# A change to a kernel

A Trainium2 kernel in raw Bass. Each change is traced through the code before it is run; then its result is given, and at the end why.

## The inputs

From the reference program:

~~~python
D_MODEL = 1024
BATCH = 1
SEQ = 256
DEPTH = 1
M_HEADS = 4
M_HEAD_DIM = D_MODEL // (2 * M_HEADS)
M_CHUNK = 64
CONV_W = 4
A_HEADS = 8
A_KV_GROUPS = 2
A_HPG = A_HEADS // A_KV_GROUPS
A_HEAD_DIM = D_MODEL // (2 * A_HEADS)
CMP_BLOCK = 32
CMP_STRIDE = 16
SEL_BLOCK = 64
SEL_TOP_N = 16
WINDOW = 512
Q_BLOCK = 128
FORCED_BONUS = 1e3
NUM_BUCKETS = 32
MAX_DISTANCE = 128
N_EXPERTS = 32
TOP_K = 4
D_EXPERT = D_MODEL
SWIGLU_LIMIT = 7.0
SWIGLU_ALPHA = 1.702
EXPERT_ROWS = 128
EPS = 1e-6
D_MIX = M_HEADS * M_HEAD_DIM + A_HEADS * A_HEAD_DIM
SPLIT_SIZES = (
    M_HEADS * M_HEAD_DIM,
    M_HEADS * M_HEAD_DIM,
    M_HEADS * M_HEAD_DIM,
    M_HEADS * M_HEAD_DIM,
    M_HEADS,
    M_HEADS,
    A_HEADS * A_HEAD_DIM,
    A_KV_GROUPS * A_HEAD_DIM,
    A_KV_GROUPS * A_HEAD_DIM,
    A_KV_GROUPS * A_HEAD_DIM,
    A_KV_GROUPS * A_HEAD_DIM,
    A_KV_GROUPS * A_HEAD_DIM,
    A_KV_GROUPS * A_HEAD_DIM,
    A_HEADS * 3,
)
D_IN = sum(SPLIT_SIZES)
DEPTH_2 = 2
def setup_inputs(seed=0):
    out = dict(first_inputs(seed))
    for name, value in second_inputs(seed + 1).items():
        if name != "x":
            out[name + "_2"] = value
    return out
def setup_inputs(seed=0):
    import zlib
    import numpy as np
    out = dict(_drawn_inputs(seed))
    spreads = {}
    factors = {'g_post_ffn': 3.16,
     'pos_cmp_k': 8.0,
     'b_router': 3.717,
     'b_up': 8.0,
     'b_down': 8.0,
     'q_norm_g_2': 8.0,
     'k_norm_g_2': 7.055,
     'lambda_q1_2': 3.279,
     'subln_g_2': 4.251,
     'b_rg_2': 8.0,
     'b_ig_2': 8.0,
     'rec_norm_g_2': 3.858,
     'norm_ffn_g_2': 3.72}
    for name, (base, spread) in spreads.items():
        noise = np.random.default_rng([zlib.crc32(name.encode()), seed]).standard_normal(out[name].shape)
        drawn = base * np.exp(spread * noise) if base else spread * noise
        out[name] = __import__('jax').numpy.asarray(drawn.astype(out[name].dtype))
    for name, factor in factors.items():
        out[name] = (out[name] * factor).astype(out[name].dtype)
    return out
~~~

## The kernel

This version passes the check below. Parts that the changes do not touch are left out, as marked.

~~~python
import math
from contextlib import ExitStack
import numpy as np
import concourse.bass as bass
from concourse import mybir
F32 = mybir.dt.float32
I32 = mybir.dt.int32
ALU = mybir.AluOpType
ACT = mybir.ActivationFunctionType
AX_X = mybir.AxisListType.X
P = 128
D = 1024
CHUNKS = D // P
S = 256
TT = S // P
# ... lines 16 to 20 left out
AH, AG, AD = 8, 2, 64
# ... lines 22 to 26 left out
E = 32
# ... lines 28 to 41 left out
SLOTS, SLOT = 13, 2048
EARLY_SLOTS = 8
EXPERT_SLABS = 12
LAYER_SLABS = 52
VECTOR_STEPS = 46
CONST_COLS = dict(ident=128, flip=128, causal=128, before=128, pick=512, iota=2 * CAP, halves=128,
# ... lines 48 to 56 left out
    half = BUCKETS // 2
# ... lines 58 to 61 left out
def constants():
# ... lines 63 to 68 left out
    put("ident", (i == j).astype(np.float32))
    put("flip", (i + j == P - 1).astype(np.float32))
    put("causal", (i <= j).astype(np.float32))
    put("before", (i < j).astype(np.float32))
# ... lines 73 to 102 left out
def rows_at(rows, base):
    out, at = {}, 0
    for name, n in rows.items():
# ... lines 106 to 129 left out
EARLY_AT = {k: n for n, k in enumerate(EARLY)}
N_EARLY = len(EARLY)
W_IN_COLS = [0, 256, 512, 768, C_KC, C_QA, C_QA + 256, C_KS, C_KW, 1024, 1280, 1536, 1792]
USED_EXPERTS = EXPERT_SLABS * E
USED_BLOCK2 = USED_EXPERTS + 1
def filled_before(slot):
    return sum(1 for n in range(N_EARLY) if n % EARLY_SLOTS == slot)
SEMS = """consts_in params_in x_in bias_rows_in small_in slab_used
params_turned params_ready x_turned residual_ready trel_made trel_out trel_copied bias_read
# ... lines 139 to 145 left out
var_ready y_var n2_var n2_sq n2_summed h2_turned h2_rows routed logits_ready logit_exp_in logit_exp gates_ready
placed listed list_turned table_ready biases_in gates_turned gates_t steps_v steps_a ada_used cmp_w_in rows_copied c_in c_turned params2_in params2_turned lam_in lam_exp lam_made lru_log""".split()
# ... lines 148 to 168 left out
def build(nc, x, c, w_ada, b_ada, g_pre_mix, g_post_mix, g_pre_ffn, g_post_ffn, w_in, b_gates, conv_qk,
          w_cmp_k, w_cmp_v, pos_cmp_k, pos_cmp_v, rel_bias, w_out, w_router, b_router, w_up, b_up,
          w_down, b_down, meta_tokens_2, norm_mix_g_2, w_in_2, q_norm_g_2, k_norm_g_2, lambda_q1_2,
# ... lines 172 to 180 left out
    with ExitStack() as ctx:
        def sb(name, shape, dt=F32, stack=ctx):
            return stack.enter_context(nc.sbuf_tensor(name, shape, dt))
        s = {n: ctx.enter_context(nc.semaphore(n)) for n in SEMS}
        slot_in = [ctx.enter_context(nc.semaphore(f"slot_in{i}")) for i in range(SLOTS)]
        pb = [ctx.enter_context(nc.psum_tensor(f"bank{i}", [P, 512], F32)) for i in range(8)]
        ring = sb("ring", [P, SLOTS, SLOT])
        cst = sb("cst", [P, cwidth])
        C = {n: cst[:, a:a + w] for n, (a, w) in cat.items()}
# ... lines 190 to 217 left out
        xin = yT[:].rearrange("p k n -> p (k n)")[:, 0:TT * D].rearrange("p (t d) -> p t d", t=TT)
# ... lines 219 to 222 left out
        spare = ring[:, EARLY_SLOTS:SLOTS, :].rearrange("p a n -> p (a n)")
        spare_at = [0]
        def in_spare(n):
            a = spare_at[0]
            spare_at[0] += n
            assert spare_at[0] <= (SLOTS - EARLY_SLOTS) * SLOT
# ... lines 229 to 231 left out
        ZC = in_spare(8 * (3 + S)).rearrange("p (k n) -> p k n", k=8)
# ... lines 233 to 262 left out
        PT = two_of(idle_h, 768, 384)
# ... lines 264 to 276 left out
        h2 = b2("h2_rows_sb", [P, TT, D])
        bup = b2("b_up_sb", [E, 2 * D])
        bdn = b2("b_down_sb", [E, D])
# ... lines 280 to 294 left out
        gl = b2("glu", [P, 512]); ln = b2("lin", [P, 512]); sg = b2("sig", [P, 512]); act_e = b2("act_e", [P, 512])
# ... lines 296 to 309 left out
        def slab(slot, k, n):
            return ring[:, slot, 0:k * n].rearrange("p (k n) -> p k n", k=k)
# ... lines 312 to 314 left out
        N_PARAM, N_PARAM2, N_SMALL = 6 + 4, 11, 3 + 2 + 4
        def sync_block1(sp):
            sp.dma_start(CR[:], c[0].rearrange("(r p) -> r p", p=P)).then_inc(s["c_in"], 16)
            at_ident = cat["ident"][0]
            sp.dma_start(cst[:, at_ident:at_ident + P], consts[:, at_ident:at_ident + P]).then_inc(s["c_in"], 16)
            sp.dma_start(xin[:], x[0].rearrange("(t p) d -> p t d", p=P)).then_inc(s["x_in"], 16)
            sp.dma_start(metain[:], meta_tokens_2).then_inc(s["x_in"], 16)
            rows = dict(b_ada=b_ada[0].rearrange("(r p) -> r p", p=P), g_pre_mix=g_pre_mix[0].rearrange("(r p) -> r p", p=P),
# ... lines 323 to 325 left out
            for name, src in rows.items():
                a = r1[name]
                sp.dma_start(PR1[a:a + ROWS1[name], :], src).then_inc(s["params_in"], 16)
            for a, src in ((0, pos_cmp_k), (CMP_BLOCK, pos_cmp_v)):
                for half in (0, AD):
                    sp.dma_start(POSR[a:a + CMP_BLOCK, half:half + AD], src[0]).then_inc(s["params_in"], 16)
            sp.dma_start(rbx[0:BUCKETS, :], rel_bias).then_inc(s["bias_rows_in"], 16)
            for n, (kind, j) in enumerate(EARLY):
                if n == 1:
                    sp.dma_start(cst[:, at_ident + P:cwidth], consts[:, at_ident + P:cwidth]).then_inc(s["consts_in"], 16)
                if n >= EARLY_SLOTS:
                    sp.wait_ge(*early_used(n - EARLY_SLOTS))
                sp.dma_start(slab(n % EARLY_SLOTS, CHUNKS, 256), slab_src(kind, j)).then_inc(slot_in[n % EARLY_SLOTS], 16)
        def scalar_loads(act):
# ... lines 340 to 343 left out
            rows = dict(norm_mix_g_2=flat(norm_mix_g_2), norm_ffn_g_2=flat(norm_ffn_g_2),
# ... lines 345 to 347 left out
            for name, src in rows.items():
                a = r2[name] - n1
                act.dma_start(PR2[a:a + ROWS2[name], :], src).then_inc(s["params2_in"], 16)
            for name, src in (("q_norm_g_2", q_norm_g_2), ("k_norm_g_2", k_norm_g_2)):
                a = r2[name] - n1
                act.dma_start(PR2[a:a + L2, :].rearrange("l (two d) -> l two d", two=2), spread(src, 2)).then_inc(s["params2_in"], 16)
            act.dma_start(wr[:], w_router[0].rearrange("(k p) n -> p k n", p=P)).then_inc(s["small_in"], 16)
            act.dma_start(brr[:], b_router).then_inc(s["small_in"], 16)
            for i, (dst, src) in enumerate(((LQ, lambda_q1_2), (LK, lambda_k1_2), (LQ, lambda_q2_2), (LK, lambda_k2_2))):
                act.dma_start(dst[2 * (i // 2):2 * (i // 2) + 2, :], src).then_inc(s["small_in"], 16)
        def gpsimd_block1(pool):
# ... lines 359 to 361 left out
            pool.memset(mean_d[:], 1.0 / D).then_inc(s["const_ready"], 1)
# ... lines 363 to 366 left out
            pool.wait_ge(s["consts_in"], 16)
# ... lines 368 to 371 left out
        def scalar_block1(act):
# ... lines 373 to 380 left out
            for t in range(TT):
                for half in range(2):
                    act.activation(xT[:, 4 * half:4 * half + 4, META + P * t:META + P * t + P],
                                   pb[2 * t + half][:].rearrange("p (k n) -> p k n", k=4), ACT.Copy)
            act.activation(xT[:, :, 0:META], pb[5][:, 0:CHUNKS * META].rearrange("p (k n) -> p k n", k=CHUNKS), ACT.Copy)\
# ... lines 386 to 388 left out
            act.activation(TR, pb[5][0:AH, 0:384], ACT.Copy).then_inc(s["trel_copied"], 1)
            act.wait_ge(s["trel_copied"], 1)
            act.dma_start(trel.ap(), TR).then_inc(s["trel_out"], 16)
            act.wait_ge(s["trel_out"], 16)
            skewed = bass.AP(trel, 0, [[1, P], [384, AH], [1, S]])
            act.dma_start(GB[:], skewed).then_inc(s["bias_read"], 16)
            for dst, src in ((WCK, w_cmp_k), (WCV, w_cmp_v)):
                for half in (0, AD):
                    act.dma_start(dst[half:half + AD, :, :], src[0].rearrange("l d e -> d l e")).then_inc(s["cmp_w_in"], 16)
            act.wait_ge(s["bias_turned"], 1)
            for b in range(4):
                ins = act.activation(BQ[:, 2 * b:2 * b + 2, :], pb[b][:].rearrange("p (h n) -> p h n", h=2), ACT.Copy)
# ... lines 401 to 416 left out
            for j in range(4):
# ... lines 418 to 420 left out
                act.activation(ZC[:, 2 * j:2 * j + 2, 3:3 + S], pair(2 + j), ACT.Copy).then_inc(s["z_out"], 1)
            z_wait(6)
            act.activation(KCV[:], pair(6), ACT.Copy).then_inc(s["z_out"], 1)
            conv_sigmoid(0)
            z_wait(7)
            act.activation(QT[:, 0:2, :], pair(7), ACT.Copy, scale=AD ** -0.5).then_inc(s["z_out"], 1)
            z_wait(8)
            act.activation(QT[:, 2:4, :], pair(8), ACT.Copy, scale=AD ** -0.5).then_inc(s["z_out"], 1)
            conv_sigmoid(1)
            for br in range(2):
                z_wait(9 + br)
                bank = pb[(9 + br) % 4]
                for g in range(AG):
                    for half in range(2):
                        act.activation(KD[AD * half:AD * half + AD, 2 * br + g, :], bank[AD * g:AD * g + AD, 0:S], ACT.Copy)
                act.activation(VS[:, br, :, :], bank[:, S:2 * S].rearrange("p (t n) -> p t n", t=2), ACT.Copy)\
# ... lines 437 to 439 left out
            for g in range(AG):
                for half in range(2):
                    act.activation(KC[AD * half:AD * half + AD, g, :], pb[5 + g][0:AD, 0:NCMP], ACT.Copy)
                ins = act.activation(VC[:, g, :], pb[5 + g][0:NCMP, 32:32 + AD], ACT.Copy)
            ins.then_inc(s["cmp_out"], 1)
            for j in range(2):
                z_wait(11 + j)
                act.activation(VM[:, :, 256 * j:256 * j + 256], pair(11 + j), ACT.Copy).then_inc(s["z_out"], 1)
# ... lines 448 to 460 left out
            act.wait_ge(s["cmp_turned"], 1)
            for b in range(4):
                ins = act.activation(PTC[:, 2 * b:2 * b + 2, :], pb[b][0:NCMP, :].rearrange("p (h n) -> p h n", h=2), ACT.Copy)
            ins.then_inc(s["cmp_pt"], 1)
            def unit_exp(u):
                act.wait_ge(s["max_ready"], u + 1)
                if u >= 3:
                    act.wait_ge(s["p_turned"], u - 2)
                bank = pb[SCORE_BANKS[u % 4]]
                act.activation(PR[:, u % 3, 0:P], bank[:, 0:P], ACT.Exp, bias=NM[:, u, 0:1], accum_out=SM[:, u, 0:1])
                act.activation(PR[:, u % 3, P:384], bank[:, P:384], ACT.Exp, bias=NM[:, u, 1:2], accum_out=SM[:, u, 1:2])\
                   .then_inc(s["prob_ready"], 1)
            def unit_copy(u):
                act.wait_ge(s["p_turned"], u + 1)
                if u >= 2:
                    act.wait_ge(s["pv_made"], u - 1)
                act.activation(PT[:, u % 2, :], pb[2 + u % 2][:, 0:384], ACT.Copy).then_inc(s["pt_ready"], 1)
                if u % 4 == 3 and u > 3:
                    heads_out(u // 4 - 1)
            def heads_out(c):
                act.wait_ge(s["pv_made"], 4 * c + 4)
                act.activation(yv[:, 4 + c, :], pb[4 + c % 2][:, 0:S], ACT.Copy).then_inc(s["ya_ready"], 1)
            for u in range(17):
                if u < 16:
                    unit_exp(u)
                if u >= 1:
                    unit_copy(u - 1)
            heads_out(3)
            act.wait_ge(s["ym_ready"], 4)
            act.wait_ge(s["pv_made"], 16)
            act.dma_start(bup[:], b_up[0]).then_inc(s["biases_in"], 16)
            act.dma_start(bdn[:], b_down[0]).then_inc(s["biases_in"], 16)
            for j in range(4):
                act.wait_ge(s["y_made"], j + 1)
                act.activation(hv[:, 2 * j:2 * j + 2, :], pb[j][:].rearrange("p (k n) -> p k n", k=2), ACT.Copy).then_inc(s["y_out"], 1)
            root("y_summed", pb[4], "y_var")
# ... lines 497 to 503 stand in the diff
            act.activation(lam_sum[:, 1:2], lam_sum[:, 0:1], ACT.Exp).then_inc(s["lam_exp"], 1)
            st(act.activation(lru_c[:, 1, :], lru_c[:, 0, :], ACT.Exp))
            act.activation(lru_c[:, 2, :], lru_c[:, 1, :], ACT.Ln, bias=ones[:, 0:1]).then_inc(s["lru_log"], 1)
            act.wait_ge(s["gates_turned"], 1)
            act.activation(gtT[:], pb[5][0:E, 0:S], ACT.Copy).then_inc(s["gates_t"], 1)
        def vector_block1(dve):
            st = Steps(dve, s["steps_v"])
            tt, ts, stt = dve.tensor_tensor, dve.tensor_scalar, dve.scalar_tensor_tensor
            pc = lambda name, n: PC[:, r1[name]:r1[name] + n]
            def modulation_rows(p):
                dve.wait_ge(s["ada_used"], 2 * p + 2)
                dve.tensor_copy(MR[:, p % 2, :], pb[mod_bank(p)][:]).then_inc(s["rows_copied"], 1)
            dve.wait_ge(s["c_sig"], 1)
            tt(sc[:], sc[:], pb[4][:, 448:448 + CHUNKS], ALU.mult).then_inc(s["c_silu"], 1)
            dve.wait_ge(s["residual_ready"], 1)
            tt(sqv, xv, xv, ALU.mult).then_inc(s["sq_ready"], 1)
            dve.wait_ge(s["var_ready"], 1)
            dve.reciprocal(rstd[:, 0:S], rstd[:, 0:S]).then_inc(s["rstd_ready"], 1)
            modulation_rows(0)
            dve.wait_ge(s["params_turned"], 1)
            dve.tensor_copy(PC[:, 0:n1], pb[4][:, 0:n1])
            dve.tensor_copy(PC[:, pos_at:n_cols], pb[4][:, n1:n1 + 64]).then_inc(s["params_ready"], 1)
            modulation_rows(1)
            dve.wait_ge(s["rstd_ready"], 1)
            st(tt(sqv, xv, spread(rstd[:, 0:S], CHUNKS), ALU.mult))
            dve.wait_ge(s["cmp_bias_made"], 1)
            dve.tensor_copy(CB[:], pb[0][:, 0:240]).then_inc(s["cmp_bias_ready"], 1)
            modulation_rows(2)
            modulation_rows(3)
            dve.wait_ge(s["params_ready"], 1)
            dve.wait_ge(s["trel_out"], 16)
            dve.wait_ge(s["ada_made"], 1)
            st(tt(mod[:, 0:16], pb[4][:, MOD_AT:MOD_AT + 16], PC[:, 0:16], ALU.add))
            st(stt(A1[:], mod[:, 8:16], 1.0, pc("g_pre_mix", CHUNKS), ALU.add, ALU.mult))
            for k in range(CHUNKS):
                ts(hv[:, k, :], sqv[:, k, :], A1[:, k:k + 1], mod[:, k:k + 1], ALU.mult, ALU.add).then_inc(s["h_ready"], 1)
            def conv(j):
                dve.wait_ge(s["z_out"], 3 + j)
                cw = lambda w, ch: PC[:, r1["conv_qk"] + 8 * w + ch:r1["conv_qk"] + 8 * w + ch + 1]
                for w in (3, 2, 1, 0):
                    for ch in (2 * j, 2 * j + 1):
                        src = ZC[:, ch, w:w + S]
                        if w == 3:
                            ins = ts(CV[:, ch, :], src, cw(w, ch), None, ALU.mult)
                        else:
                            ins = stt(CV[:, ch, :], src, cw(w, ch), CV[:, ch, :], ALU.mult, ALU.add)
# ... lines 550 to 758 left out
        def tensor_block1(pe):
            mm, tp = pe.matmul, pe.transpose
            ident = C["ident"]
            def arrive(n):
                pe.wait_ge(slot_in[n % EARLY_SLOTS], 16 * (n // EARLY_SLOTS + 1))
                return slab(n % EARLY_SLOTS, CHUNKS, 256)
# ... lines 765 to 783 left out
            pe.wait_ge(s["c_in"], 32)
            tp(pb[4][:, 448:448 + CHUNKS], CR[:], ident[0:CHUNKS, 0:CHUNKS]).then_inc(s["c_turned"], 1)
            pe.wait_ge(s["x_in"], 32)
            for t in range(TT):
                for k in range(CHUNKS):
                    tp(pb[2 * t + k // 4][:, P * (k % 4):P * (k % 4) + P], xin[:, t, P * k:P * k + P], ident)
            for k in range(CHUNKS):
                ins = tp(pb[5][:, META * k:META * k + META], metain[:, P * k:P * k + P], ident[0:META, 0:META])
# ... lines 792 to 799 left out
            pe.wait_ge(s["params_in"], 16 * N_PARAM)
            tp(pb[4][:, 0:n1], PR1[:], ident[0:n1, 0:n1])
            tp(pb[4][:, n1:n1 + 64], POSR[:], ident[0:64, 0:64]).then_inc(s["params_turned"], 1)
            pe.wait_ge(s["bias_rows_in"], 16)
            pe.wait_ge(s["consts_in"], 16)
# ... lines 805 to 809 left out
            for t in range(TT):
                for i in range(NCMP):
                    a = P * t - CMP_STRIDE * i + 224
                    dst = pb[0][:, 0:240].rearrange("p (par q hh i) -> p par q hh i", par=2, q=2, hh=4)[:, :, t, :, i]
                    ins = mm(dst, C["fwd"][0:nb, a:a + P], by_par, start=True, stop=True)
# ... lines 815 to 823 left out
            pe.wait_ge(s["bias_read"], 16)
# ... lines 825 to 831 left out
            def columns(dst, w, first=False):
                for k in range(CHUNKS):
                    if first:
                        pe.wait_ge(s["h_ready"], k + 1)
                    ins = mm(dst, w(k), hv[:, k, :], start=(k == 0), stop=(k == CHUNKS - 1))
                return ins
            def rows(dst, w, t):
                for k in range(CHUNKS):
                    ins = mm(dst, hv[:, k, P * t:P * t + P], w(k), start=(k == 0), stop=(k == CHUNKS - 1))
# ... lines 841 to 843 left out
            columns(unit(0)[0:MH, 0:S], lambda k: wg[:, k, 0:4], first=True)
            columns(pb[0][0:MH, S:2 * S], lambda k: wg[:, k, 4:8]).then_inc(s["z_made"], 1)
            for t in range(TT):
                ins = rows(unit(1)[:, 24 * t:24 * t + 24], lambda k: wga[:, k, :], t)
# ... lines 848 to 863 left out
            for br in range(2):
# ... lines 865 to 867 left out
                for t in range(TT):
                    ins = rows(bank[:, S + P * t:S + P * t + P], lambda k: w[:, k, P:2 * P], t)
# ... lines 870 to 872 left out
            pe.wait_ge(s["cmp_w_in"], 16 * 4)
# ... lines 874 to 883 left out
            for j in range(2):
                w = arrive(EARLY_AT["w_in", 9 + j])
                bank = unit(11 + j)
                for t in range(TT):
                    ins = rows(bank[:, S * t:S * t + S], lambda k: w[:, k, :], t)
# ... lines 889 to 897 left out
            tp(pb[5][:, 0:n2], PR2[:], ident[0:n2, 0:n2]).then_inc(s["params2_turned"], 1)
# ... lines 899 to 901 left out
            for t in range(TT):
                ins = tp(pb[6][:, MH * t:MH * t + MH], GW[:, 5, P * t:P * t + P], ident[0:MH, 0:MH])
# ... lines 904 to 941 left out
            for h in range(AH):
                for t in range(TT):
                    ins = tp(pb[h // 2][0:NCMP, S * (h % 2) + P * t:S * (h % 2) + P * t + P], CL[:, 8 * (h % 2) + 4 * t + h // 2, :], ident)
            ins.then_inc(s["cmp_turned"], 1)
            def scores(u):
# ... lines 947 to 950 left out
                mm(bank[:, 0:P], ident, BQ[:, h, P:S], start=True, stop=False)
                mm(bank[:, 0:P], QT[half(h), h // 2, 0:P], key[:, 0:P], start=False, stop=True)
                mm(bank[:, P:384], ident, BQ[:, h, :], start=True, stop=False)
                mm(bank[:, P:384], QT[half(h), h // 2, P:S], key, start=False, stop=True).then_inc(s["scored"], 1)
            def turn(u):
# ... lines 956 to 958 left out
                for b in range(3):
                    ins = tp(pb[2 + u % 2][:, P * b:P * b + P], PR[:, u % 3, P * b:P * b + P], ident)
                ins.then_inc(s["p_turned"], 1)
            def values(u):
# ... lines 963 to 967 left out
                dst, p, v = pb[4 + c % 2][half(h), :], PT[:, u % 2, :], slice(AD * g, AD * g + AD)
                mm(dst[:, 0:S], VS[:, br, 0, v], p[:, 0:S], start=(br == 0), stop=False)
                ins = mm(dst[:, P:S], VS[:, br, 1, v], p[:, S:384], start=False, stop=False)
                if br:
                    ins = mm(dst[:, 0:S], VC[:, g, :], PTC[:, h, :], start=False, stop=True)
# ... lines 973 to 993 left out
                    for k in range(CHUNKS):
                        ins = mm(pb[j][:, S * m:S * m + S], w[:, k, P * m:P * m + P], yv[:, k, :], start=(k == 0), stop=(k == CHUNKS - 1))
                ins.then_inc(s["y_made"], 1)
                if j >= 2:
                    y_mean(j - 2)
            y_mean(2)
            y_mean(3).then_inc(s["y_summed"], 1)
            for k in range(CHUNKS):
                pe.wait_ge(s["n2_sq"], k + 1)
                ins = mm(pb[5][:, 0:S], mean_d[:], sqv[:, k, :], start=(k == 0), stop=(k == CHUNKS - 1))
            ins.then_inc(s["n2_summed"], 1)
            for t in range(TT):
                for k in range(CHUNKS):
                    if t == 0:
                        pe.wait_ge(s["h2_ready"], k + 1)
                    mm(pb[6][:, E * t:E * t + E], hv[:, k, P * t:P * t + P], wr[:, k, :], start=(k == 0), stop=False)
                ins = mm(pb[6][:, E * t:E * t + E], ones[0:1, :], brr[:], start=False, stop=True)
            ins.then_inc(s["routed"], 1)
            for b in range(4):
                for i in range(4):
                    k = 4 * (b % 2) + i
                    ins = tp(pb[b][:, P * i:P * i + P], hv[:, k, P * (b // 2):P * (b // 2) + P], ident)
                ins.then_inc(s["h2_turned"], 1)
            pe.wait_ge(s["logits_ready"], 1)
            m0, m1 = RW[:, 5, 0, :], RW[:, 5, 1, :]
            mm(pb[7][:, 0:E], C["before"], m0, start=True, stop=True)
            mm(pb[7][:, E:2 * E], ones[:], m0, start=True, stop=False)
            mm(pb[7][:, E:2 * E], C["before"], m1, start=False, stop=True)
            mm(pb[7][:, 2 * E:3 * E], ones[:], m0, start=True, stop=False)
            mm(pb[7][:, 2 * E:3 * E], ones[:], m1, start=False, stop=True).then_inc(s["placed"], 1)
            pe.wait_ge(s["lam_exp"], 1)
            mm(pb[4][:, 0:2], lam_sum[:, 1:2].broadcast_to([4, P]), C["pair"][0:4, :], start=True, stop=True).then_inc(s["lam_made"], 1)
            pe.wait_ge(s["listed"], 1)
            tp(pb[6][0:1, 256:256 + ITEMS + 1], pickc[0:ITEMS + 1, :], ident[0:ITEMS + 1, 0:ITEMS + 1]).then_inc(s["list_turned"], 1)
            for t in range(TT):
                ins = tp(pb[5][0:E, P * t:P * t + P], gx[:, t, 0:E], ident)
# ... lines 1030 to 1044 stand in the diff
                    sp.wait_ge(*early_used(max(n for n in range(N_EARLY) if n % EARLY_SLOTS == j)))
# ... lines 1046 to 1072 stand in the diff
            used_sem, used_base = used
            def gather(i):
                pe.wait_ge(q["sel_ready"], i + 1)
                for k in range(CHUNKS):
                    for t in range(TT):
                        ins = mm(bankG[:, CAP * k:CAP * k + CAP], h2[:, t, P * k:P * k + P], psel[:, t, :], start=(t == 0), stop=(t == 1))
                ins.then_inc(q["gathered"], 1)
            def scatter(i, done):
                pe.wait_ge(q["y_rows"], i + 1)
                pe.wait_ge(q["pg_rows"], i + 1)
                for k in range(4):
                    for half in range(2):
                        bank = pb[4 + 2 * half + k // 2]
                        r = slice(CAP * half, CAP * half + CAP)
                        ins = mm(bank[:, S * (k % 2):S * (k % 2) + S], ye[r, P * k:P * k + P], pgt[r, :],
                                 start=False, stop=False, skip_group_check=True)
                ins.then_inc(done, 1)
            gather(0)
            with pe.Fori(0, count) as i:
                pe.wait_ge(q["hot_ready"], i + 1)
                pe.wait_ge(q["u_free"], i + 1)
                for b, bank in enumerate((bankU0, bankU1)):
                    for half in range(2):
                        a = D * b + 512 * half
                        ins = mm(bank[CAP * half:CAP * half + CAP, :], hot[:], bup[:, a:a + 512], start=True, stop=False)
# ... lines 1098 to 1104 stand in the diff
                            ins = mm(bank[CAP * half:CAP * half + CAP, :], xe[:, k, :], ring[:, k, a:a + 512], start=False, stop=(k == CHUNKS - 1))
                    ins.then_inc(used_sem, 1)
                pe.wait_ge(q["pg_rows"], i + 1)
                gather(i + 1)
                scatter(i, q["scattered"])
                pe.wait_ge(q["pg_ready"], i + 1)
                pe.wait_ge(q["x_rows"], i + 2)
                for t in range(TT):
                    ins = tp(bankG[:, P * t:P * t + P], pg[:, t, :], ident)
# ... lines 1114 to 1125 stand in the diff
                        ins = mm(bankY[CAP * half:CAP * half + CAP, :], rows_, w[:, 512 * half:512 * half + 512], start=(k == 0), stop=(k == CHUNKS - 1))
                    if k % 2:
                        ins.then_inc(used_sem, 1)
            scatter(count, q["acc_done"])
        def tensor_experts(pe):
            pe.wait_ge(s["gates_t"], 1)
            pe.wait_ge(s["table_ready"], 1)
            pe.wait_ge(s["biases_in"], 32)
            pe.wait_ge(s["h2_rows"], 4)
# ... lines 1135 to 1145 stand in the diff
            act.activation(xe[:], bankG[:].rearrange("p (k n) -> p k n", k=CHUNKS), ACT.Copy).then_inc(q["x_rows"], 1)
            with act.Fori(0, count) as i:
                act.wait_ge(q["u_free"], i + 2)
                act.activation(sg[:], gl[:], ACT.Sigmoid, scale=ALPHA).then_inc(q["sig_ready"], 1)
                act.wait_ge(q["gathered"], i + 2)
                act.activation(xe[:], bankG[:].rearrange("p (k n) -> p k n", k=CHUNKS), ACT.Copy).then_inc(q["x_rows"], 1)
                act.wait_ge(q["pg_turned"], i + 2)
                act.wait_ge(q["scattered"], i + 1)
                act.activation(pgt[:], bankG[:, 0:S], ACT.Copy).then_inc(q["pg_rows"], 1)
                act.wait_ge(used_sem, used_base + EXPERT_SLABS * i + EXPERT_SLABS)
                act.activation(ye[:], bankY[:], ACT.Copy).then_inc(q["y_rows"], 1)
            act.wait_ge(q["acc_done"], 1)
        def scalar_experts(act):
            scalar_pass(act, q1, used1, E)
            n = act.value_load(table[0:1, 2, 0:1], min_val=0, max_val=ITEMS)
            with act.If(n > 0):
                scalar_pass(act, q2, used2, n)
        def vector_pass(dve, q, used, count, place, expert):
            ts = dve.tensor_scalar
            used_sem, used_base = used
            def select(j):
                for t in range(TT):
                    ins = ts(psel[:, t, :], C["iota"][:, 0:CAP], pmx[:, t, bass.ds(j, 1)], None, ALU.is_equal)
                ins.then_inc(q["sel_ready"], 1)
            def one_hot(e):
                dve.tensor_copy(hot[:], cst[0:E, bass.ds(cat["ident"][0] + e, 1)].broadcast_to([E, CAP])).then_inc(q["hot_ready"], 1)
            dve.memset(ye[:], 0.0).then_inc(q["y_rows"], 1)
            dve.memset(pgt[:], 0.0).then_inc(q["pg_rows"], 1)
            dve.sem_inc(q["u_free"], 1)
            dve.sem_inc(q["pg_turned"], 1)
            select(place(0))
            one_hot(expert(0))
            with dve.Fori(0, count) as i:
                dve.wait_ge(q["gathered"], i + 1)
                select(place(i + 1))
                dve.wait_ge(q["bias_used"], i + 1)
# ... lines 1182 to 1187 left out
                dve.wait_ge(used_sem, used_base + EXPERT_SLABS * i + 8)
# ... lines 1189 to 1194 left out
                dve.tensor_tensor(act_e[:], ln[:], sg[:], ALU.mult).then_inc(q["act_ready"], 1)
                dve.wait_ge(q["act_turned"], i + 1)
                dve.tensor_copy(actT[:], bankY[:].rearrange("p (c n) -> p c n", c=4)).then_inc(q["act_t"], 1)
            dve.wait_ge(q["acc_done"], 1)
        def vector_experts(dve):
            dve.wait_ge(s["table_ready"], 1)
            dve.wait_ge(s["gates_ready"], 1)
            vector_pass(dve, q1, used1, E, lambda i: i, lambda i: i)
            n = dve.value_load(table[0:1, 2, 0:1], min_val=0, max_val=ITEMS)
            with dve.If(n > 0):
                vector_pass(dve, q2, used2, n,
# ... lines 1206 to 1221 left out
        XR = flat_fa[:, 0:4 * (T2 + 3)].rearrange("p (k n) -> p k n", k=4)
        FSv = flat_fa[:, 0:4 * T2].rearrange("p (k n) -> p k n", k=4)
        part = lambda i: flat_fa[:, 1100 + 4 * T2 * i:1100 + 4 * T2 * (i + 1)].rearrange("p (k n) -> p k n", k=4)
        XC, GT, RG, IG = (part(i) for i in range(4))
        ATL = flat_fa[:, 1100 + 16 * T2:1484 + 16 * T2]
        outb = QK[:].rearrange("p k n -> p (k n)")[:, 0:TT * D].rearrange("p (t d) -> p t d", t=TT)
# ... lines 1228 to 1230 left out
        t2 = {n: (s[v[0]] if v else ctx.enter_context(nc.semaphore(n))) for n, v in AGAIN.items()}
# ... lines 1232 to 1238 left out
            if i < 14:
                return 8, 256, w_out_2[l, :, 256 * (i - 10):256 * (i - 10) + 256]
            if i < 36:
                a = 256 * ((i - 14) // 2) + FF * ((i - 14) % 2)
                return 8, 256, w_gu_2[l, :, a:a + 256]
            m, half = (i - 36) // 2, (i - 36) % 2
            return 11, P, w_down_2[l, 11 * P * half:11 * P * half + 11 * P, P * m:P * m + P]
        def sync_block2(sp):
            with sp.Fori(0, L2) as l:
                for i in range(LAYER_SLABS):
                    if i == 6:
                        sp.wait_ge(q1["acc_done"], 1)
                        sp.wait_ge(*at("gates_made", 4 * l))
                        for r, src in enumerate((w_rg_2, w_ig_2)):
                            for half in range(2):
                                sp.dma_start(WG[HD2 * half:HD2 * half + HD2, r, :, :],
                                             src[l].rearrange("(a two) d e -> two d a e", two=2)[half]).then_inc(t2["gate_w_in"], 16)
                    sp.wait_ge(s["slab_used"], USED_BLOCK2 + LAYER_SLABS * l + i - SLOTS + 1)
                    k, n, src = layer_slab(l, i)
                    sp.dma_start(slab(i % SLOTS, k, n), src.rearrange("(k p) n -> p k n", p=P)).then_inc(slot_in[i % SLOTS], 16)
            sp.wait_ge(*at("rows_out", 4))
            sp.dma_start(out[0].rearrange("(t p) d -> p t d", p=P), outb).then_inc(t2["stored"], 16)
            sp.wait_ge(t2["stored"], 16)
        def tensor_block2(pe):
            mm, tp, ident = pe.matmul, pe.transpose, C["ident"]
            for k in range(CHUNKS):
                pe.wait_ge(*at("m_sq", k // 2 + 1))
                ins = mm(pb[0][:, 0:S], ones[:], sq[:, k, 0:S], start=(k == 0), stop=(k == CHUNKS - 1))
            ins.then_inc(t2["m_summed"], 1)
            def mean_part(k, sem, count, done):
                pe.wait_ge(*at(sem, count))
                ins = mm(pb[4][:, 0:T2], ones[:], sq[:, k, :], start=(k == 0), stop=(k == CHUNKS - 1), skip_group_check=True)
                if k == CHUNKS - 1:
                    ins.then_inc(t2[done], 1)
            for k in range(CHUNKS):
# ... lines 1274 to 1280 stand in the diff
                    for k in range(CHUNKS):
                        if made:
                            pe.wait_ge(*at(made, 8 * l + k + 1))
                        ins = mm(bank[:, 0:T2], w[:, k, P * m:P * m + P], src[:, k, :], start=(k == 0), stop=(k == CHUNKS - 1))
                    return ins
                def unit(u):
                    if u >= 4:
                        pe.wait_ge(*at("z2_out", 20 * l + u - 3))
                    return pb[u % 4]
                def units(i, u):
                    w = arrive(i)
                    for m in range(2):
                        ins = chunk(unit(u + m), w, m, hT, "n_h" if u + m == 0 else None)
                        if m == 0:
                            ins.then_inc(t2["z2_made"], 1)
                    ins.then_inc(s["slab_used"], 1)
                    mm(pb[7][:, 511:512], mean_d[:], ones[:, 0:1], start=True, stop=True).then_inc(t2["z2_made"], 1)
                for i in range(4):
                    units(i, 2 * i)
                for r in range(2):
                    pe.wait_ge(*at("qk_sq", 2 * l + r + 1))
                    if r == 1:
                        pe.wait_ge(*at("qk_root", 8 * l + 4))
                    for k in range(4):
                        ins = mm(pb[4 + k][:, 0:T2], C["halves"], sq[:, 4 * r + k, :], start=True, stop=True)
                        ins.then_inc(t2["qk_mean"], 1)
                for j in range(2):
                    w = arrive(4 + j)
                    bank = unit(8 + 2 * j)
                    for t in range(2):
                        for k in range(CHUNKS):
                            ins = mm(bank[:, 256 * t:256 * t + 256], hT[:, k, P * t:P * t + P], w[:, k, :], start=(k == 0), stop=(k == CHUNKS - 1))
                    ins.then_inc(t2["z2_made"], 1)
                    bank = unit(9 + 2 * j)
                    for k in range(CHUNKS):
                        ins = mm(bank[0:META, 0:256], hT[:, k, 2 * P:T2], w[:, k, :], start=(k == 0), stop=(k == CHUNKS - 1))
                    ins.then_inc(s["slab_used"], 1)
# ... lines 1318 to 1325 left out
                for i in range(6, 10):
# ... lines 1327 to 1332 left out
                    ins.then_inc(s["slab_used"], 1)
# ... lines 1334 to 1336 left out
                def scores(h):
                    if h >= 2:
                        pe.wait_ge(*at("prob2", 4 * l + h - 1))
                    for c in range(2):
# ... lines 1341 to 1343 left out
                        mm(bank[:, 0:P], ident, C["future"], start=False, stop=False, skip_group_check=True)
                        mm(bank[:, P:384], QK[r, h, P:2 * P], QK[r, 4 + h, 0:2 * P], start=False, stop=False, skip_group_check=True)
                        ins = mm(bank[:, 256:384], ident, C["future"], start=False, stop=True, skip_group_check=True)
                    ins.then_inc(t2["scored2"], 1)
                def turn(h):
# ... lines 1349 to 1351 left out
                    for b in range(3):
                        ins = tp(pb[2][:, P * b:P * b + P], PB[:, h % 2, 0, P * b:P * b + P], ident)
# ... lines 1354 to 1368 left out
                for c in range(2):
# ... lines 1370 to 1373 left out
                    mm(pb[6 + c][:, TAIL:T2], ident, C["future_tail"], start=False, stop=True, skip_group_check=True)\
# ... lines 1375 to 1391 left out
                for b in range(3):
                    n = min(P, T2 - P * b)
                    ins = tp(pb[2][0:n, P * b:P * b + P], PL[:, 0, P * b:P * b + n], ident)
# ... lines 1395 to 1414 left out
                for i in range(10, 14):
# ... lines 1416 to 1423 left out
                    ins.then_inc(s["slab_used"], 1)
# ... lines 1425 to 1430 left out
                for j in range(NF // 2):
                    if j >= 2:
                        pe.wait_ge(*at("gu_out", 11 * l + j - 1))
                    for r in range(2):
# ... lines 1435 to 1437 left out
                        ins.then_inc(s["slab_used"], 1)
                    mm(pb[4 * (j % 2) + 3][:, 511:512], mean_d[:], ones[:, 0:1], start=True, stop=True).then_inc(t2["gu_made"], 1)
                pe.wait_ge(*at("gu_out", 11 * l + 11))
                for m in range(CHUNKS):
                    if m >= 4:
                        pe.wait_ge(*at("down_added", 8 * l + m - 3))
                    for half in range(2):
# ... lines 1445 to 1448 left out
                        ins.then_inc(s["slab_used"], 1)
# ... lines 1450 to 1454 left out
            for b in range(4):
                for i in range(4):
                    k = 4 * (b % 2) + i
                    a = META + P * (b // 2)
                    ins = tp(pb[b][:, P * i:P * i + P], xT[:, k, a:a + P], ident)
                ins.then_inc(t2["x_out"], 1)
        def scalar_block2(act):
            def root(dst, src, scale):
                return act.activation(dst, src, ACT.Sqrt, bias=eps[:], scale=scale)
            for b in range(4):
                act.activation(yv[:, 2 * b:2 * b + 2, :], pb[4 + b][:].rearrange("p (k n) -> p k n", k=2), ACT.Copy).then_inc(t2["m_y"], 1)
            act.wait_ge(*at("m_summed", 1))
            root(rstd[:, 0:S], pb[0][:, 0:S], 1.0 / D).then_inc(t2["m_root"], 1)
            with act.Fori(0, L2) as l:
                act.wait_ge(*at("n_summed", l + 1))
                root(rstd[:], pb[4][:, 0:T2], 1.0 / D).then_inc(t2["n_root"], 1)
                for u in range(8):
                    act.wait_ge(*at("z2_made", 20 * l + u + 1))
                    act.activation(QK[:, u, :], pb[u % 4][:, 0:T2], ACT.Copy).then_inc(t2["z2_out"], 1)
# ... lines 1474 to 1476 left out
                for j in range(2):
                    act.wait_ge(*at("z2_made", 20 * l + 9 + 2 * j))
                    act.activation(V2[:, 0:2, 256 * j:256 * j + 256], pb[2 * j][:].rearrange("p (t n) -> p t n", t=2), ACT.Copy)\
                       .then_inc(t2["z2_out"], 1)
                    act.wait_ge(*at("z2_made", 20 * l + 10 + 2 * j))
                    act.activation(V2[0:META, 2, 256 * j:256 * j + 256], pb[1 + 2 * j][0:META, 0:256], ACT.Copy)\
                       .then_inc(t2["z2_out"], 1)
                for u in range(12, 20):
                    act.wait_ge(*at("z2_made", 20 * l + u + 1))
                    dst = XR[:, u - 12, 3:3 + T2] if u < 16 else GT[:, u - 16, :]
                    act.activation(dst, pb[u % 4][:, 0:T2], ACT.Copy).then_inc(t2["z2_out"], 1)
# ... lines 1488 to 1509 left out
                act.activation(ATL[:, 0:2 * P], pb[2][:, 0:2 * P], ACT.Copy)
                act.activation(ATL[0:META, 2 * P:384], pb[2][0:META, 2 * P:384], ACT.Copy).then_inc(t2["tail_t"], 1)
                exps(1)
                for h in range(H2):
# ... lines 1514 to 1516 left out
                    act.activation(AT[:, h % 2, :], pb[2][:, 0:384], ACT.Copy).then_inc(t2["at2"], 1)
# ... lines 1518 to 1521 left out
                    act.activation(yT[:, h, :], bank, ACT.Copy)
# ... lines 1523 to 1539 left out
                root(rstd[:], pb[4][:, 0:T2], 1.0 / D).then_inc(t2["f_root"], 1)
# ... lines 1541 to 1547 left out
            for b in range(4):
                act.wait_ge(*at("x_out", b + 1))
                act.activation(outb[:, b // 2, 512 * (b % 2):512 * (b % 2) + 512], pb[b][:], ACT.Copy).then_inc(t2["rows_out"], 1)
        def vector_block2(dve):
# ... lines 1552 to 1569 left out
            first = st.n
            with dve.Fori(0, L2) as l:
                st = Steps(dve, t2["steps2"], first + VECTOR_STEPS * l)
# ... lines 1573 to 1599 left out
                for w in (3, 2, 1, 0):
                    for c in range(4):
                        src = XR[:, c, w:w + T2]
                        cw = col("conv_w_2", 16 * l + 4 * w + c)
                        if w == 3:
                            ins = ts(XC[:, c, :], src, cw, col("conv_b_2", 4 * l + c), ALU.mult, ALU.add)
                        else:
                            ins = stt(XC[:, c, :], src, cw, XC[:, c, :], ALU.mult, ALU.add)
# ... lines 1608 to 1714 left out
        block = ctx.enter_context(nc.Block())
# ... lines 1716 to 1739 left out
_INS = ['x', 'c', 'w_ada', 'b_ada', 'g_pre_mix', 'g_post_mix', 'g_pre_ffn', 'g_post_ffn', 'w_in', 'b_gates', 'conv_qk',
        'w_cmp_k', 'w_cmp_v', 'pos_cmp_k', 'pos_cmp_v', 'rel_bias', 'w_out', 'w_router', 'b_router', 'w_up', 'b_up',
        'w_down', 'b_down', 'meta_tokens_2', 'norm_mix_g_2', 'w_in_2', 'q_norm_g_2', 'k_norm_g_2', 'lambda_q1_2',
        'lambda_k1_2', 'lambda_q2_2', 'lambda_k2_2', 'subln_g_2', 'conv_w_2', 'conv_b_2', 'w_rg_2', 'b_rg_2',
        'w_ig_2', 'b_ig_2', 'lru_L_2', 'rec_norm_g_2', 'w_out_2', 'norm_ffn_g_2', 'w_gu_2', 'w_down_2']
_OUTS = [((1, S, D), 'float32')]
def kernel(**inputs):
# ... lines 1747 to 1756 left out
    for i, (shape, dtype) in enumerate(_OUTS):
# ... lines 1758 to 1763 left out
~~~

## The check

Each version is built for the chip and then run in the instruction-level simulator with its race detector on. The run must end, and the outputs must be finite and agree with the reference within bounds. A version can fail by a data race, a semaphore race, a deadlock, NaN or inf, wrong values, a read of memory that it has not written, or a refusal by the build. The simulator fills memory that was never written with NaN and refuses most reads of bytes that still belong to an earlier tile.

## Change 1, to the kernel above

~~~diff
--- before.py
+++ after.py
@@ -497,7 +497,8 @@
             root("n2_summed", pb[5], "n2_var")
             for b in range(4):
                 act.wait_ge(s["h2_turned"], b + 1)
-                act.activation(h2[:, b // 2, 512 * (b % 2):512 * (b % 2) + 512], pb[b][:], ACT.Copy).then_inc(s["h2_rows"], 1)
+                rows = h2[:, b // 2, :].rearrange("q (k p) -> q k p", k=CHUNKS)[:, :, 64 * (b % 2):64 * (b % 2) + 64]
+                act.activation(rows, pb[b][:].rearrange("q (p k) -> q k p", k=CHUNKS), ACT.Copy).then_inc(s["h2_rows"], 1)
             act.wait_ge(s["logit_exp_in"], 1)
             act.activation(RW[:, 4, :, :], RW[:, 3, :, :], ACT.Exp).then_inc(s["logit_exp"], 1)
             act.wait_ge(s["lam_in"], 1)
@@ -1030,15 +1031,25 @@
             ins.then_inc(s["gates_turned"], 1)
         q1 = {n: ctx.enter_context(nc.semaphore(f"main_{n}")) for n in PASS_SEMS}
         q2 = {n: ctx.enter_context(nc.semaphore(f"extra_{n}")) for n in PASS_SEMS}
-        extra_in = ctx.enter_context(nc.semaphore("extra_slabs_in"))
         used1, used2 = (s["slab_used"], 0), (ctx.enter_context(nc.semaphore("extra_slab_used")), 0)
         bankU0, bankU1, bankY, bankG = pb[0], pb[1], pb[2], pb[3]
         FIRST = [1, 2, 3, 4, 8, 9, 10, 11, 5, 6, 7, 0]
-        def expert_slab(e, j):
+        UNITS = [(0, 2), (2, 2), (4, 2), (6, 2), (8, 1), (9, 1), (10, 1), (11, 1)]
+        extra_in = [(s["x_in"], 32), (s["consts_in"], 16), (s["params_in"], 16 * N_PARAM), (s["bias_rows_in"], 16),
+                    (s["c_in"], 32), (s["bias_read"], 16), (s["cmp_w_in"], 64), (s["trel_out"], 16)]
+        def expert_slabs(e, j, n):
             if j < 8:
-                return ring[:, j, :], w_up[0, e, P * j:P * j + P, :]
-            r = 2 * P * (j - 8)
-            return slab(j, 2, D), w_down[0, e, r:r + 2 * P, :].rearrange("(a p) n -> p a n", p=P)
+                return ring[:, j:j + n, :], w_up[0, e].rearrange("(p r) n -> p r n", r=CHUNKS)[:, j:j + n, :]
+            half, i = (j - 8) // 2, (j - 8) % 2
+            rows = w_down[0, e, 4 * P * half:4 * P * half + 4 * P, :].rearrange("(p c) n -> p c n", c=4)
+            return slab(j, 2, D), rows[:, 2 * i:2 * i + 2, :]
+        def unit_of(j):
+            return j // 2 if j < 8 else j - 4
+        def slot_fills(j):
+            if j >= EXPERT_SLABS:
+                return 0
+            first, n = UNITS[unit_of(j)]
+            return E + n - 1 if j == first else 0
         def sync_experts(sp):
             for j in FIRST:
                 if j < EARLY_SLOTS:
@@ -1046,27 +1057,27 @@
                 elif j == EARLY_SLOTS:
                     sp.wait_ge(s["qk_ready"], 4)
                     sp.wait_ge(s["cmp_out"], 1)
-                dst, src = expert_slab(0, j)
-                sp.dma_start(dst, src).then_inc(slot_in[j], 16)
+                dst, src = expert_slabs(0, j, 1)
+                sp.dma_start(dst, src).then_inc(slot_in[UNITS[unit_of(j)][0]], 16)
             with sp.Fori(1, E) as e:
-                for j in range(EXPERT_SLABS):
-                    sp.wait_ge(s["slab_used"], EXPERT_SLABS * (e - 1) + j + 1)
-                    dst, src = expert_slab(e, j)
+                for j, n in UNITS:
+                    sp.wait_ge(s["slab_used"], EXPERT_SLABS * (e - 1) + j + n)
+                    dst, src = expert_slabs(e, j, n)
                     sp.dma_start(dst, src).then_inc(slot_in[j], 16)
             sp.wait_ge(s["table_ready"], 1)
             n = sp.value_load(table[0:1, 2, 0:1], min_val=0, max_val=ITEMS)
             with sp.If(n > 0):
                 e = sp.value_load(table[0:1, 1, 0:1], min_val=0, max_val=E - 1)
-                for j in range(EXPERT_SLABS):
-                    sp.wait_ge(s["slab_used"], EXPERT_SLABS * (E - 1) + j + 1)
-                    dst, src = expert_slab(e, j)
-                    sp.dma_start(dst, src).then_inc(extra_in, 16)
+                for u, (j, k) in enumerate(UNITS):
+                    sp.wait_ge(s["slab_used"], EXPERT_SLABS * (E - 1) + j + k)
+                    dst, src = expert_slabs(e, j, k)
+                    sp.dma_start(dst, src).then_inc(extra_in[u][0], 16)
                 with sp.Fori(1, n) as m:
                     e = sp.value_load(table[0:1, 1, bass.ds(m, 1)], min_val=0, max_val=E - 1)
-                    for j in range(EXPERT_SLABS):
-                        sp.wait_ge(used2[0], EXPERT_SLABS * (m - 1) + j + 1)
-                        dst, src = expert_slab(e, j)
-                        sp.dma_start(dst, src).then_inc(extra_in, 16)
+                    for u, (j, k) in enumerate(UNITS):
+                        sp.wait_ge(used2[0], EXPERT_SLABS * (m - 1) + j + k)
+                        dst, src = expert_slabs(e, j, k)
+                        sp.dma_start(dst, src).then_inc(extra_in[u][0], 16)
                 sp.wait_ge(q2["acc_done"], 1)
         def tensor_pass(pe, q, used, count, arrived):
             mm, tp, ident = pe.matmul, pe.transpose, C["ident"]
@@ -1098,7 +1109,8 @@
                 ins.then_inc(q["bias_used"], 1)
                 pe.wait_ge(q["x_rows"], i + 1)
                 for k in range(CHUNKS):
-                    pe.wait_ge(*arrived(k, i))
+                    if k % 2 == 0:
+                        pe.wait_ge(*arrived(unit_of(k), i))
                     for b, bank in enumerate((bankU0, bankU1)):
                         for half in range(2):
                             a = D * b + 512 * half
@@ -1114,12 +1126,12 @@
                 ins.then_inc(q["pg_turned"], 1)
                 pe.wait_ge(q["act_ready"], i + 1)
                 for c in range(4):
-                    ins = tp(bankY[:, P * c:P * c + P], act_e[:, P * c:P * c + P], ident)
+                    ins = tp(bankY[:, P * c:P * c + P], act_e[:].rearrange("q (p c) -> q c p", c=4)[:, c, :], ident)
                 ins.then_inc(q["act_turned"], 1)
                 pe.wait_ge(q["act_t"], i + 1)
                 for k in range(CHUNKS):
                     if k % 2 == 0:
-                        pe.wait_ge(*arrived(8 + k // 2, i))
+                        pe.wait_ge(*arrived(unit_of(8 + k // 2), i))
                     w = slab(8 + k // 2, 2, D)[:, k % 2, :]
                     rows_ = actT[:, k % 4, CAP * (k // 4):CAP * (k // 4) + CAP]
                     for half in range(2):
@@ -1135,11 +1147,14 @@
             for k in range(CHUNKS):
                 pe.matmul(pb[4 + k // 2][:, S * (k % 2):S * (k % 2) + S], bdn[:, P * k:P * k + P], gtT[:],
                           start=(k % 2 == 0), stop=False, skip_group_check=True)
-            tensor_pass(pe, q1, used1, E, lambda j, i: (slot_in[j], 16 * (filled_before(j) + i + 1)))
+            def main_arrived(u, i):
+                j, n = UNITS[u]
+                return slot_in[j], 16 * (filled_before(j) + n + i)
+            tensor_pass(pe, q1, used1, E, main_arrived)
             pe.matmul(bankG[:, 0:1], mean_d[:], ones[:, 0:1], start=True, stop=True).then_inc(s["slab_used"], 1)
             n = pe.value_load(table[0:1, 2, 0:1], min_val=0, max_val=ITEMS)
             with pe.If(n > 0):
-                tensor_pass(pe, q2, used2, n, lambda j, i: (extra_in, 16 * EXPERT_SLABS * (i + 1)))
+                tensor_pass(pe, q2, used2, n, lambda u, i: (extra_in[u][0], extra_in[u][1] + 16 * (i + 1)))
         def scalar_pass(act, q, used, count):
             used_sem, used_base = used
             act.wait_ge(q["gathered"], 1)
@@ -1274,7 +1289,8 @@
                 mean_part(k, "n_sq", k + 1, "n_summed")
             with pe.Fori(0, L2) as l:
                 def arrive(i):
-                    slot, before = i % SLOTS, filled_before(i % SLOTS) + (E if i % SLOTS < EXPERT_SLABS else 0)
+                    slot = i % SLOTS
+                    before = filled_before(slot) + slot_fills(slot)
                     pe.wait_ge(slot_in[slot], 16 * (before + 4 * l + i // SLOTS + 1))
                     return slab(slot, 8, 256) if i < 36 else slab(slot, 11, P)
                 def chunk(bank, w, m, src, made=None):
~~~

### Trace

1. The hunks, in order.
- scalar_block1: the four copies out of pb[0..3] into h2 permute columns; s["h2_rows"] keeps its count.
- Slab helpers: the extra_in semaphore is replaced by eight reused (semaphore, base) pairs; UNITS, expert_slabs, unit_of and slot_fills are new; w_up and w_down rows are laid out differently in ring slots 0 to 11.
- sync_experts: expert 0 is still loaded slab by slab but increments slot_in of the unit's first slot; later experts load by unit; extra items increment extra_in[u].
- tensor_pass: waits per unit; act_e is transposed with a column step of 4; w_down waits go through unit_of.
- tensor_experts: main_arrived and the extra-pass lambda carry new counts.
- tensor_block2: arrive uses slot_fills.

2. Does the h2 permutation match w_up? Bank b column c is feature 512*(b%2)+c, because `k = 4 * (b % 2) + i` fills columns 128*i. The input view "q (p k) -> q k p", k=8, reads column 8p+k for p in 0..63. The output goes to h2 column 128k + 64*(b%2) + p. So h2 column 128k+p' holds feature 8p'+k. Checks: b=0, p=0, k=7 gives feature 7 at column 896; b=1, p=63, k=7 gives 512+511=1023 at column 1023. gather reads `h2[:, t, P*k:P*k+P]`, so xe[:, k, :] has feature 8p+k on partition p. The ring holds `"(p r) n -> p r n"` with r=k, row 8p+k. These match. Both activation operands are [128, 8, 64] float32, PSUM in and SBUF out, legal for ScalarE.

3. Does w_down match the activation order? For k, slot 8+k//2 has half=k//4 and i=(k//2)%2, and `[:, k % 2, :]` is c=2i+k%2=k%4. Its row is 512*(k//4)+4p+k%4. k=0 gives 4p; k=5 gives slot 10, half 1, c=1, row 512+4p+1; k=7 gives 512+4p+3. The transpose of `"q (p c) -> q c p"[:, c, :]` places act_e[q, 4p+c] on partition p, and actT[:, k%4, CAP*(k//4)...] takes the half k//4. The features agree. Output columns and both biases keep their order. The step of 4 float32 lies within one partition, so it is a legal free-dimension step.

4. Shapes and bounds. `ring[:, j:j + n, :]` is [128, n, 2048], the source likewise; a unit of two reaches at most slot 7. The down slab is [128, 2, 1024] on both sides. Each DMA has contiguous runs, far below the descriptor limit in the Trainium skill's DMA page. Slot bounds close.

5. Reuse of slots by later experts. For unit (0,2), sync waits slab_used >= 12(e-1)+2. PE increments slab_used once after each up k, so both slots 0 and 1 have been read. Unit (6,2) waits for 12(e-1)+8; (8,1) waits for 12(e-1)+9, given after two down k. The last, (11,1), waits for 12(e-1)+12. No overwrite of a live slab.

6. Steady counts. Slot 0 gets filled_before(0) early fills, two for expert 0, then one each for 31 experts: E+1, matching `E + n - 1`. main_arrived(0, i) is 16*(filled_before(0)+2+i): i=0 needs both slabs, i=1 one more, i=31 gives filled_before(0)+33. Slot 1 gets zero expert increments, and slot_fills(1)=0. Slot 8 gets 32: E+1-1. Slot 12 gets 0. Block 2's arrive counts agree.

7. Extra semaphores. Bases are x_in 32 (two DMAs), consts_in 16, c_in 32, cmp_w_in 64 (four), bias_read 16, trel_out 16, params_in 160, bias_rows_in 16, all final totals of the early DMAs printed. The extra DMAs come after table_ready and after slab_used from expert 31, past PE's own early waits. One unit per semaphore, and the next item waits on used2 that follows the previous arrival wait. The count closes.

8. Expert 0 loads now cross slots: slab 1 does `.then_inc(slot_in[UNITS[unit_of(j)][0]], 16)`, that is slot_in[0]. Is every early wait on slot_in[0] over when slab 1 is issued? Sync, for j=1, waits only `early_used(max(n ... n % EARLY_SLOTS == 1))`, the last early slab of slot 1. The early wait on slot 0 is `pe.wait_ge(slot_in[n % EARLY_SLOTS], 16 * (n // EARLY_SLOTS + 1))`.

9. Which early slab is last in slot 0? EARLY itself is left out. FIRST is [1,2,3,4,8,...,5,6,7,0]: slot 0 is the last to be waited on, which fits a final early slab in slot 0. The sizes agree: w_ada has 6*1024/256=24 slabs, W_IN_COLS 13, w_out 4, total 41, whose last index 40 falls in slot 0, with 33 in slot 1. Under that count indices 37 to 40 are w_out in slots 5,6,7,0, just the ones FIRST puts after the down slabs. This is an inference from printed constants.

10. Run of slot_in[0] with that list: n=0,8,16,24,32 give 80. n=40 is issued after slab 32 is used and should lift it to 96. Sync then needs only slab 33 used and issues expert slab 1, also +16 on slot_in[0]. PE's wait for n=40 is >= 96, reached at w_out j=3, after attention. Nothing orders slab 1's issue after that wait: early_used(33) concerns an earlier use. Both DMAs can be in flight together, and 96 can be made of increments from slab 1 with slab 40 partly missing.

11. Could one SP queue order them? The Trainium skill's "DMA: Bandwidth & Descriptors" says completion is not FIFO per issuing engine, and that two DMAs in flight sharing one semaphore let a wait pass before the earlier has landed. So the order is not given. Before the change, slot_in[1] took slab 1 after slab 33 had been used, and slot_in[0] took slab 0 only after the last slot 0 use.

12. The other pairs. Slab 3 increments slot_in[2] after slab 2's wait for 34 used; slab 5 increments slot_in[4] after 36 used; slab 7 increments slot_in[6] after 38 used. Only the pair (0,1) loads its second member before its first slot is finished. The main wait at 128 (80+16+32) needs all increments, so it is sound.

13. Weighing. Permutations, slot reuse and totals hold. The fault is slot_in[0]: the early wait for the last slot 0 slab can be met by expert slab 1. It occurs on every schedule as an unordered increment, before the expert pass. The numbers would normally be right, since slab 40 lands long before use, so the failure would be the detector's report of a semaphore race. The remaining doubt is the unseen EARLY list and how strictly that wait is judged.

Verdict before the run: it fails with a semaphore race (chance of passing: 17 in 100).

### Result

The version failed with a semaphore race.

~~~text
SemaphoreRace: PE (I-4334) waits for semaphore $202 slot_in0 >= 96, which can be met by SP (I-141) (incremented it to 96) and also by SP (I-143) (incremented it to 112): on hardware the wait may pass after either.
~~~

## Trying a fix

Steps 8 to 10 found it: PE's `slot_in0 >= 96` counts early slab 40 (I-141), while I-143, giving 112, is likely expert slab 1. Moving 1 behind 0 in `FIRST` places its increment after SP's wait for slot 0's last use; the other pairs already have that order.

~~~diff
--- before.py
+++ after.py
@@ -1034,5 +1034,5 @@
         used1, used2 = (s["slab_used"], 0), (ctx.enter_context(nc.semaphore("extra_slab_used")), 0)
         bankU0, bankU1, bankY, bankG = pb[0], pb[1], pb[2], pb[3]
-        FIRST = [1, 2, 3, 4, 8, 9, 10, 11, 5, 6, 7, 0]
+        FIRST = [2, 3, 4, 8, 9, 10, 11, 5, 6, 7, 0, 1]
         UNITS = [(0, 2), (2, 2), (4, 2), (6, 2), (8, 1), (9, 1), (10, 1), (11, 1)]
         extra_in = [(s["x_in"], 32), (s["consts_in"], 16), (s["params_in"], 16 * N_PARAM), (s["bias_rows_in"], 16),
~~~

SP issues slab 1 only after `early_used` for slot 0, so after PE's wait for 96. Both members are still waited for at 128, and no count, slot or byte changes. No wait is added, and the waits now ahead of slab 1's load are for work before the expert pass, so no deadlock is expected. The main doubt is a hidden second fault: the reused `extra_in` semaphores may also serve in the left-out `AGAIN` table, where extra increments would upset fixed counts. Chance of passing: 84 in 100.

The patched version passed the check.

The pass confirms that the reported race is gone and that no second fault shows in the simulator; the patched version was not run on a chip. The patch cures the fault, relying on the left-out `early_used` doing what its name says. It gives up the early start of slab 1's load, which now waits for slot 0's last early use. The forecast's doubt about `AGAIN` was a guess at left-out lines. The run reports no fault there, and does not show whether the branch `n > 0` was taken.

## Why change 1 failed

A wait for at least a count can be passed early by an increment that it did not count. Such an increment is safe when it is ordered after the wait, or after the increments that the wait counted; it races when it is ordered after neither. That rule is the simulator's semaphore check, and SP issuing both loads in turn gives neither order.

Before the change, `then_inc(slot_in[j], 16)` kept each load on its own slot's semaphore, so the guard on the slot's last early use also covered that semaphore's early waits.

A chip could be harmed: PE could read a partly filled slab (not run).

The trace in hindsight. The forecast before the first run was right. Steps 8 and 10 decided it.

Step 9 rested on the left-out `EARLY` list and inferred 41 early slabs. The count in the message fits the six fills of slot 0 that step 10 derived. Step 13's "slab 40 lands long before use" was a guess that no run shows. Step 7 named only PE's early waits.

The patched version keeps the reused extra semaphores, the permuted layouts and the unit loads, and the check reported no fault in them. The trace named no second fault.

To carry over. When a change merges per-slot DMA semaphores into one per group, check for each load and each earlier wait on the semaphore it now increments: when the load is issued, either that wait must be over or the increments that it counts must have arrived. A guard on the slot being overwritten does not order waits on another slot's semaphore that come after the use it guards.
